# A change to a kernel

A Trainium2 kernel in raw Bass. Each change is traced through the code before it is run; then its result is given, and at the end why.

## The inputs

From the reference program:

~~~python
D_MODEL = 1024
BATCH = 1
SEQ = 256
DEPTH = 1
CHUNK = 64
EPS = 1e-6
GLA_HEADS = 4
GLA_DK = 128
GLA_DV = 128
GLA_LOWRANK = 16
GLA_TAU = 16.0
GLA_QK = GLA_HEADS * GLA_DK
GLA_V = GLA_HEADS * GLA_DV
SGU_GROUPS = 4
SGU_GROUP_DIM = 128
SGU_BLOCK = 128
SGU_W = SGU_GROUPS * SGU_GROUP_DIM
PEER_HEADS = 8
PEER_DKEY = 256
PEER_NKEYS = 128
PEER_TOPK = 16
PEER_EXPERTS = PEER_NKEYS * PEER_NKEYS
PEER_TOKEN_BLOCK = 128
IN_COLS = (GLA_QK, GLA_QK, GLA_V, GLA_V, GLA_LOWRANK, SGU_W, SGU_W, D_MODEL, D_MODEL)
IN_WIDTH = sum(IN_COLS)
GRID_W = 64
CTX_LEN = 256
RET_HEADS = 4
RET_DK = 256
RET_DV = 512
RET_CHUNK = 128
FOURIER_GROUPS = 4
FOURIER_DG = 256
D_FF = 2816
ROPE_BASE = 10000.0
N_MOD = 9
RET_QK = RET_HEADS * RET_DK
RET_V = RET_HEADS * RET_DV
FOURIER_W = FOURIER_GROUPS * FOURIER_DG
IN_COLS_2 = 2 * RET_QK + 2 * RET_V + FOURIER_W + 2 * D_MODEL
_drawn_inputs = setup_inputs
def setup_inputs(seed=0):
    out = dict(first_inputs(seed))
    for name, value in second_inputs(seed + 1).items():
        if name != "x":
            out[name + "_2"] = value
    return out
def setup_inputs(seed=0):
    import zlib
    import numpy as np
    out = dict(_drawn_inputs(seed))
    spreads = {}
    factors = {'gla_norm_g': 3.865,
     'sgu_ln_g': 6.014,
     'sgu_ln_b': 6.093,
     'sgu_b': 3.85,
     'final_g': 2.771,
     'c_ctx_2': 3.789,
     'b_ada_2': 3.154,
     'norm_ffn1_2': 8.0,
     'norm_mix_2': 8.0,
     'ret_gn_w_2': 25.823,
     'norm_ffn2_2': 31.095,
     'norm_final_2': 8.103}
    for name, (base, spread) in spreads.items():
        noise = np.random.default_rng([zlib.crc32(name.encode()), seed]).standard_normal(out[name].shape)
        drawn = base * np.exp(spread * noise) if base else spread * noise
        out[name] = __import__('jax').numpy.asarray(drawn.astype(out[name].dtype))
    for name, factor in factors.items():
        out[name] = (out[name] * factor).astype(out[name].dtype)
    return out
~~~

## The kernel

This version passes the check below. Parts that the changes do not touch are left out, as marked.

~~~python
import concourse.bass as bass
from concourse import mybir
from contextlib import ExitStack
F32 = mybir.dt.float32
F32R = mybir.dt.float32r
U32 = mybir.dt.uint32
ACT = mybir.ActivationFunctionType
ALU = mybir.AluOpType
AXX = mybir.AxisListType.X
P = 128
D = 1024
KB = D // P
# ... lines 13 to 28 left out
PRE = 32
# ... lines 30 to 32 left out
EARLY = 12
OWN = 6
# ... lines 35 to 61 left out
def last_pre(slot):
    return max(c for c in C_PRE if c % 4 == slot)
# ... lines 64 to 70 left out
N_GLA, N_PEER, N_CTX1, N_FINAL, N_FFN1, N_MIX, N_CTXMIX, N_FFN2 = range(8)
# ... lines 72 to 82 left out
class Tally:
    def __init__(self, eng, sem, spacer=None):
        self.eng, self.sem, self.spacer, self.n, self.it, self.per = eng, sem, spacer, 0, None, 0
    def link(self, ins):
        self.n += 1
        ins.then_inc(self.sem, 1)
        self.eng.wait_ge(self.sem, at(self.n, self.per, self.it))
    def apart(self):
        self.eng.sem_inc(self.spacer, 1)
# ... lines 92 to 103 left out
def build(nc, a, out):
    ctx = ExitStack()
    with ctx:
        s = Sems(nc, ctx)
        base = 16512
        place = [0]
        def sb(name, shape, offset=None, dt=F32):
            size = 4
            for d in shape[1:]:
                size *= d
            if offset is None:
                offset = place[0]
            place[0] = offset + (size + 31) // 32 * 32
            return nc.alloc_sbuf_tensor_at(name, shape, dt, offset=base + offset)
# ... lines 118 to 120 left out
        H = sb("H", [P, KB, T])
        AHP = place[0]
        AH = sb("AH", [P, 2, T], dt=F32R)
        AL = sb("AL", [P, 2, T], dt=F32R)
        REG = place[0]
        G = sb("G", [P, NKEYS, T])
        OFF = 192
        HOME = place[0] + OFF
        XHLP = sb("XHLP", [P, 2, KB, T], HOME - 160, dt=F32R)
        XHP, XLP = XHLP[:, 0, :, :], XHLP[:, 1, :, :]
        XHL = sb("XHL", [P, 2, KB, T], HOME, dt=F32R)
        XH, XL = XHL[:, 0, :, :], XHL[:, 1, :, :]
# ... lines 133 to 138 left out
        EPSC = sb("EPSC", [P, 1])
        LGD = sb("LGD", [P, 4, 8])
        CS = sb("CS", [P, KB, 32])
        RTOK = sb("RTOK", [P, 2, TT])
        assert base + place[0] <= nc.sbuf_usable_end
# ... lines 144 to 157 left out
        TMP8 = sb("TMP8", [P, KB, T])
        RMS = sb("RMS", [P, T])
# ... lines 160 to 172 left out
        assert place[0] <= KEEP
        K12T = sb("K12T", [P, 2, P], KEEP)
        QT = sb("QT", [P, 4, T])
        assert place[0] <= REG + 131072
# ... lines 177 to 179 left out
        assert place[0] <= REG + 28672
# ... lines 181 to 184 left out
        assert place[0] <= REG + 28672
# ... lines 186 to 190 left out
        IAU = sb("IAU", [P, 2, TT, PEER_HEADS, TOPK], dt=U32)
        IF = sb("IF", [P, 2, TT, PEER_HEADS, TOPK], dt=U32)
        EQ = sb("EQ", [P, PEER_HEADS, TOPK, TOPK], dt=U32)
        SEL = sb("SEL", [P, 3, TT, PEER_HEADS, TOPK])
# ... lines 195 to 202 stand in the diff
        IOTA = sb("IOTA", [P, P])
        SLT = sb("SLT", [P, 4, T], AHP)
        assert place[0] <= REG
        HX = sb("HX", [P, KB, 2 * T], HOME)
        XH2 = sb("XH2", [P, KB * 2 * T], REG, dt=F32R)
        XL2 = sb("XL2", [P, KB * 2 * T], dt=F32R)
        R2 = place[0]
# ... lines 210 to 218 left out
        assert place[0] <= REG + 131072
# ... lines 220 to 222 left out
        R3 = place[0]
# ... lines 224 to 232 left out
        PTL = sb("PTL", [P, 4, T], place[0] - 4096, dt=F32R)
# ... lines 234 to 236 left out
        KH = sb("KH", [P, 2, 2 * T], place[0] - 4096, dt=F32R)
        MASK = sb("MASK", [P, 2, 2, T])
        ROPE = sb("ROPE", [P, 2, T])
        assert place[0] <= REG + 131072
# ... lines 241 to 243 left out
        assert place[0] <= R3
# ... lines 245 to 250 left out
        assert place[0] <= REG + 131072
# ... lines 252 to 254 left out
        IDENT2 = sb("IDENT2", [P, P], AHP)
# ... lines 256 to 261 left out
        assert place[0] <= REG
        DIAG = sb("DIAG", [P, KB, P], 49152)
        G3B = sb("G3B", [P, D])
        assert place[0] <= 57344
        Y1 = sb("Y1", [P, TT, D], HOME)
        SQT = sb("SQT", [P, TT, D])
        assert place[0] <= HOME + 16384
        HXT = sb("HXT", [P, TT, D], REG + 8192 + OFF)
        LASTG = sb("LASTG", [P, D], REG + 24576 + 512)
        ps = ctx.enter_context(nc.psum_tensor("ps", [P, 8, 512], F32))
        def col(name, k):
            return CL[:, COLS[name] + k:COLS[name] + k + 1]
        X_, C_ = slice(0, T), slice(T, 2 * T)
# ... lines 275 to 279 left out
        hi_ready = s["hi_ready"]
        lo_ready = s["lo_ready"]
        chunk_done = s["chunk_done"]
        ring_evac = s["ring_evac"]
# ... lines 284 to 289 stand in the diff
        U_BRANCH = U_FEAT + 28
        U_WOUT = U_BRANCH + 8
        U_WQ = U_WOUT + 8
        U_PRE = U_WQ + 16
        U_GATES = U_PRE + PRE
        U_PROJ = U_GATES + 16
        U_WOUT2 = U_PROJ + 8
        U_END = U_WOUT2 + 8
        block = ctx.enter_context(nc.Block())
        @block.sync
        def _(sp):
            def load(slot, c, count=0):
                sp.dma_start(RAW[:, slot, :], a["wstream"][c]).then_inc(landed[slot], 16)
            def load_x(q):
                sp.dma_start(H[:, 2 * q:2 * q + 2, :], a["xT"][:, 2 * q:2 * q + 2, :]).then_inc(s[f"x_landed{q}"], 16)
# ... lines 305 to 313 left out
            def load_early(i):
                if i >= 4:
                    sp.wait_ge(s["early_used"], i - 3)
# ... lines 317 to 331 left out
            for c in range(4 * looped, ADA_END):
# ... lines 333 to 343 left out
                if (c - C0["pre"]) % 2 == 0 and 4 <= i < EARLY:
# ... lines 345 to 349 left out
            for tt, half, ready, n in ((0, 0, "out_act", 1), (0, 1, "out_act", 2), (1, 1, "out_dve", 1)):
                d = slice(half * 512, half * 512 + 512)
# ... lines 352 to 355 left out
        def _(pool):
# ... lines 357 to 359 left out
            def add_squares(n, done):
                for k in range(1, KB):
# ... lines 362 to 364 left out
                    pool.tensor_tensor(TMP8[:, 0, :], TMP8[:, 0, :], TMP8[:, k, :], ALU.add).then_inc(s["sq_added"], 1)
            add_squares(N_GLA, 0)
            pool.wait_ge(s["const_landed"], 16 * 11)
            pool.wait_ge(s["sq_added"], KB - 1)
            pool.memset(WST[64:128, :, 0:64], 0.0).then_inc(s["pool_consts"], 1)
            pool.wait_ge(s["pool_consts"], 4)
            pool.memset(CS[:, :, :], 0.0).then_inc(s["cs_zeroed"], 1)
            pool.wait_ge(s["cs_zeroed"], 1)
# ... lines 373 to 378 stand in the diff
                                   ALU.subtract).then_inc(lo_ready, 1)
            add_squares(N_PEER, KB - 1)
            pool.wait_ge(lo_ready, C0["wq"] + 2)
            pool.wait_ge(s["sq_added"], 2 * (KB - 1))
            for c in [*range(C0["wq"] + 2, C0["pre"]), *C_PRE]:
                pool_lo(c)
            pool.wait_ge(chunk_done, last_pre(2) + 1)
            pool.iota(IOTA[:, :], [[1, P]], 0, 0, allow_small_or_imprecise_dtypes=True).then_inc(s["iota_ready"], 1)
# ... lines 387 to 389 left out
            pool.wait_ge(s["act_hots"], UNITS)
            pool_lo(C0["peer"] + 1)
            pool.wait_ge(chunk_done, C0["peer"] + PRE + 3 + 2 * 63 + 1)
# ... lines 393 to 395 left out
            pool.dma_start(IDENT2[:, :], a["ident"]).then_inc(s["tables_landed"], 16)
# ... lines 397 to 407 left out
        def _(act):
# ... lines 409 to 417 left out
            def norm_root(n, rms):
                act.wait_ge(s["norm_sum"], n + 1)
                act.activation(rms, ps[:, NORM_BANK[n], 0:T], ACT.Sqrt, bias=EPSC[:, 0:1],
                               scale=1.0 / D).then_inc(s["norm_rms"], 1)
            def norm_round(n, k, tmp, xh, shift=None):
# ... lines 423 to 425 left out
                else:
                    ins = act.activation(xh[:, k, :], tmp[:, k, :], ACT.Identity, bias=shift(k))
# ... lines 428 to 437 left out
            act.activation(RMS[:, 0:1], EPSC[:, 0:1], ACT.Copy)
            act.wait_ge(s["cols_landed"], 16)
            for q in range(4):
                act.wait_ge(s[f"x_landed{q}"], 16)
                for k in range(2 * q, 2 * q + 2):
                    act.activation(XRA[:, 0, k, :], H[:, k, :], ACT.Copy, scale=col("norm1", k)).then_inc(s["xra_hi"], 1)
                split_hi(q)
            for k in range(KB):
                norm_square(N_GLA, k, H, TMP8)
            for c in range(2, 13):
                split_hi(c + 2)
                if c == 4:
                    norm_root(N_GLA, RMS[:, :])
                if c in (5, 8, 12):
                    n = {5: 0, 8: 1, 12: 2}[c]
                    act.wait_ge(chunk_done, 4 * n + 4)
                    act.wait_ge(s["rtok_ready"], 1)
                    for tt in range(TT):
# ... lines 456 to 463 stand in the diff
                    split_hi(C0["feat"] + 3)
                    act.wait_ge(s["const_landed"], 16 * 11)
                    act.wait_ge(s["z_ready"], 1)
                    act.activation(LGD[:, 1, :], LGD[:, 0, :], ACT.Abs)
                    step.link(act.activation(LG1[:, :, :], ps[:, 4:6, :], ACT.Abs))
                    split_hi(C0["feat"] + 4)
                    act.activation(LGD[:, 1, :], LGD[:, 1, :], ACT.Exp, scale=-1.0)
                    step.link(act.activation(LG1[:, :, :], LG1[:, :, :], ACT.Exp, scale=-1.0))
                    act.activation(LG1[:, :, :], LG1[:, :, :], ACT.Ln, bias=ONES[:, 0:1]).then_inc(s["ln_ready"], 1)
                    act.activation(LGD[:, 2, :], LGD[:, 1, :], ACT.Ln, bias=ONES[:, 0:1]).then_inc(s["lgd_ready"], 1)
                elif round_ == 1:
                    act.wait_ge(s["sgu_var"], 1)
                    act.activation(MV[:, :, 1:2], MV[:, :, 1:2], ACT.Sqrt, bias=EPSC[:, 0:1]).then_inc(s["sgu_std"], 1)
                elif round_ == 2:
# ... lines 478 to 481 left out
                elif round_ == 4:
                    act.wait_ge(s["o_ready"], 1)
                    o_ps = ps[:, 4:6, :].rearrange("p b (h t) -> p (b h) t", t=T)
                    act.activation(OG[:, :, :], o_ps, ACT.Copy, scale=float(P) ** -0.5).then_inc(s["og_ready"], 1)
                    act.activation(SQ2[:, :, :], o_ps, ACT.Square, scale=float(P) ** -0.5).then_inc(s["og_sq"], 1)
                elif round_ == 5:
                    act.wait_ge(s["og_sum"], 1)
                    act.activation(RMS2[:, :, :], ps[:, 6:8, :].rearrange("p b (h t) -> p (b h) t", t=T), ACT.Sqrt,
                                   bias=EPSC[:, 0:1], scale=1.0 / P).then_inc(s["og_rms"], 1)
            for n, func in enumerate((ACT.Copy, ACT.Silu, ACT.Gelu_apprx_tanh) + 4 * (ACT.Sigmoid,)):
                for j in range(4):
# ... lines 493 to 496 left out
                    act.activation(PROJ[:, 4 * n + j, :], ps[:, (U_FEAT + j) % 4, 0:T], func).then_inc(ring_evac, 1)
# ... lines 498 to 508 left out
            def merged_hi(m):
                act.wait_ge(s["mg_ready"], m + 1)
                act.activation(XH[:, m, :], MG[:, m, :], ACT.Copy).then_inc(s["m_hi"], 1)
# ... lines 512 to 516 left out
            def raw_hi(m):
                act.wait_ge(ring_evac, U_WOUT + m + 1)
                act.activation(XRP[:, 0, m, :], H[:, m, :], ACT.Copy, scale=col("norm2", m)).then_inc(s["xrp_hi"], 1)
            for m in range(KB):
                split_hi(C0["wout"] + m + 2)
                if m:
                    raw_hi(m - 1)
                    norm_square(N_PEER, m - 1, H, TMP8)
            raw_hi(KB - 1)
            norm_square(N_PEER, KB - 1, H, TMP8)
            def scores(i):
                act.wait_ge(s["scores_ready"], i + 5)
                act.wait_ge(s["rtok_ready"], 2)
                for tt in range(TT):
                    ins = act.activation(SC[:, i, tt, :], ps[:, 4 + i % 4, tt * P:tt * P + P], ACT.Copy,
                                         scale=RTOK[:, 1, tt:tt + 1])
                ins.then_inc(s["sc_ready"], 1)
            act.sem_inc(s["sc_ready"], 4)
            for i in range(16):
                split_hi(C0["wq"] + i + 2)
                if i == 3:
                    for k in range(5):
                        norm_round(N_PEER, k, TMP8, XHP)
                act.wait_ge(chunk_done, C0["wq"] + i + 1)
                act.wait_ge(s["scores_ready"], i + 1)
                act.activation(QT[:, i % 4, :], ps[:, (U_WQ + i) % 4, 0:T], ACT.Copy).then_inc(ring_evac, 1)
                if i == 4:
                    for k in range(5, KB):
                        norm_round(N_PEER, k, TMP8, XHP)
                if i == 0:
                    norm_root(N_PEER, RMS[:, :])
                for done in ((), (), (), (0, 1), (2, 3))[i] if i < 5 else (i - 1,):
# ... lines 549 to 554 stand in the diff
                    split_hi(C_PRE[i + 2])
                act.wait_ge(chunk_done, c + 1)
                act.activation(G[:, PRE_ROW + i, :], ps[:, (U_PRE + i) % 4, 0:T],
                               ACT.Gelu_apprx_tanh).then_inc(ring_evac, 1)
# ... lines 559 to 561 left out
                if i == PRE - 5:
                    act.wait_ge(s["slots_turned"], 1)
                    act.activation(SLT[:, 0:2, :], ps[:, 4, :].rearrange("p (a t) -> p a t", t=T), ACT.Copy)
                    act.activation(SLT[:, 2, :], ps[:, 5, 0:T], ACT.Copy)
                    act.activation(SLT[:, 3, :], ps[:, 5, 0:T], ACT.Copy, scale=-1.0).then_inc(s["slots_ready"], 1)
                for g in range(EARLY_GROUPS):
                    if i == AFTER[4 * g + 3] + 1:
# ... lines 569 to 594 stand in the diff
                act.wait_ge(s["onehot_used"], n + 3)
                act.activation(G[:, 0:PRE_ROW, 8 * n:8 * n + 8],
                               ps[:, 2 * (n % 2):2 * (n % 2) + 2, :].rearrange("p b (t i) -> p i (b t)", t=4)[:, 0:PRE_ROW, :],
                               ACT.Copy).then_inc(s["g_ready"], 1)
# ... lines 599 to 606 left out
            PQ = PC + PRE
            def pre_hi(i, it=None):
# ... lines 609 to 611 left out
                dst = AH[:, i % 2, :] if it is None else AH[:, i % 2, :].unsqueeze(1)
                act.activation(dst, src, ACT.Copy).then_inc(s["a_hi"], 1)
            def expert_hi(e, it=None):
# ... lines 615 to 617 left out
                dst = AH[:, e % 2, :] if it is None else AH[:, e % 2, :].unsqueeze(1)
# ... lines 619 to 627 left out
            with act.Fori(0, PRE // 4 - 1) as it:
# ... lines 629 to 631 left out
            for i in range(PRE - 3, PRE):
                split_hi(PC + 4 + i)
                if i < PRE - 1:
# ... lines 635 to 658 left out
            for e in range(CTX_E, NE - 2):
# ... lines 660 to 665 left out
                elif i == 2:
                    norm_root(N_CTX1, RMS5[:, C_])
                elif i in (5, 6):
# ... lines 669 to 679 left out
            norm(N_FINAL, H, TMP16[:, :, X_], RMS5[:, X_], None, (s["peer_added"], lambda k: k // 2 + 1))
            split_hi(C0["up1"] + 2)
            split_hi(C0["up1"] + 3)
            def ffn(n, up, down, width):
                def up_block(f, i0, it=None, ahead=True):
# ... lines 685 to 693 left out
                    act.activation(dst, HT[:, f, 0:width].unsqueeze(1), ACT.Copy).then_inc(s["ffn_hi"], 1)
# ... lines 695 to 726 left out
            with act.Fori(0, RH) as it:
# ... lines 728 to 737 left out
                for j in range(5, 8):
                    split_hi(HC + j + 2, it, 12)
                    if j == 6:
                        act.wait_ge(s["p_ready"], it + 1)
                        act.activation(EF[:, :, :], DIST[:, 0, :, :], ACT.Exp, scale=LGD[:, 3, bass.ds(it, 1)]).then_inc(s["decay_exp"], 1)
                        act.activation(EB[:, :, :], DIST[:, 1, :, :], ACT.Exp, scale=LGD[:, 3, bass.ds(it + RH, 1)]).then_inc(s["decay_exp"], 1)
# ... lines 744 to 758 left out
                act.activation(OMV[:, :, 1:2], OMV[:, :, 1:2], ACT.Sqrt, bias=EPSC[:, 0:1]).then_inc(s["o_std"], 1)
                act.wait_ge(s["yt_ready"], at(2, 1, it))
                act.activation(YRH[:, bass.ds(it * 4, 4), :], YT[:, :, :], ACT.Copy).then_inc(s["yr_hi"], 1)
            def gate(i, it=None):
                act.wait_ge(chunk_done, at(C0["gates"] + i + 1, 4, it))
                dst = GS[:, i:i + 1, :] if it is None else GS[:, bass.ds(it * 4 + i, 1), :]
                act.activation(dst, ps[:, (U_GATES + i) % 4, 0:T].unsqueeze(1), ACT.Sigmoid).then_inc(ring_evac, 1)
# ... lines 766 to 798 left out
            norm(N_FFN2, HX[:, :, X_], TMP16[:, :, X_], RMS5[:, X_], XH2_8, (ring_evac, lambda k: U_WOUT2 + k + 1),
# ... lines 800 to 804 left out
            def square(tt, half):
                d = slice(half * 512, half * 512 + 512)
# ... lines 807 to 809 left out
            def root(tt):
                act.wait_ge(s["y_squared"], 2 * tt + 2)
                act.wait_ge(s["y_bias"], tt + 1)
                act.activation(SROOT[:, tt, :], SSUM[:, tt, 1:2], ACT.Sqrt, bias=SBIAS[:, tt, :],
                               scale=1.0 / D).then_inc(s["y_root"], 1)
            def scaled(tt, half):
                d = slice(half * 512, half * 512 + 512)
                act.wait_ge(s[f"y_gain{tt}"], half + 1)
                act.wait_ge(s["y_inverse"], tt + 1)
                act.activation(Y1[:, tt, d], Y1[:, tt, d], ACT.Copy, scale=SROOT[:, tt, :]).then_inc(s["out_act"], 1)
# ... lines 820 to 831 left out
        def _(dve):
# ... lines 833 to 838 left out
            def norm_inverse(n, rms):
                dve.wait_ge(s["norm_rms"], n + 1)
                step.link(dve.reciprocal(rms, rms))
# ... lines 842 to 844 left out
            def tokens_copy(n, bank, at0):
                dve.wait_ge(s["rtok_turned"], n + 1)
                r = ps[:, bank, at0:at0 + 2 * TT].rearrange("p (t o) -> p t o", t=TT)
                dve.tensor_copy(RTOK[:, n, :].unsqueeze(2), r[:, :, 0:1]).then_inc(s["rtok_ready"], 1)
                dve.wait_ge(s["rms_inverse"], n + 1)
            def norm_scale(n, k, src, dst, rms, gain):
                dve.scalar_tensor_tensor(dst[:, k, :], src[:, k, :], gain(k), rms,
                                         ALU.mult, ALU.mult).then_inc(s["norm_out"], 1)
            def norm_rest(n, k, tmp, xh, xl, shift):
                dve.wait_ge(s["norm_hi"], SPLIT_NORM[n] * KB + k + 1)
                if shift is None:
                    ins = dve.tensor_tensor(xl[:, k, :], tmp[:, k, :], xh[:, k, :].bitcast(F32), ALU.subtract)
                else:
                    ins = dve.scalar_tensor_tensor(xl[:, k, :], tmp[:, k, :], shift(k), xh[:, k, :].bitcast(F32),
                                                   ALU.add, ALU.subtract)
                ins.then_inc(s["norm_lo"], 1)
            def norm(n, src, tmp, rms, xh, xl, gain, shift=None):
                norm_inverse(n, rms)
                for k in range(KB):
                    norm_scale(n, k, src, tmp, rms, gain)
                    if xh is not None and k:
                        norm_rest(n, k - 1, tmp, xh, xl, shift)
                if xh is not None:
                    norm_rest(n, KB - 1, tmp, xh, xl, shift)
            dve.sem_inc(ring_evac, U_FEAT)
            for q in range(4):
                for k in range(2 * q, 2 * q + 2):
                    dve.wait_ge(s["xra_hi"], k + 1)
                    dve.scalar_tensor_tensor(XRA[:, 1, k, :], H[:, k, :], col("norm1", k), XRA[:, 0, k, :].bitcast(F32),
# ... lines 874 to 891 stand in the diff
            def glu(round_, j):
                if (round_, j) == (0, 1):
                    dve.wait_ge(s["tok_ready"], 3)
                    for tt in range(TT):
                        ins = dve.bn_stats(ST6[:, tt, :], SV[:, tt, :])
                    step.link(ins)
# ... lines 898 to 900 left out
                elif (round_, j) == (0, 3):
# ... lines 902 to 907 left out
                elif (round_, j) == (1, 1):
                    dve.wait_ge(s["sgu_std"], 1)
                    step.link(dve.reciprocal(MV[:, :, 1:2], MV[:, :, 1:2]))
# ... lines 911 to 913 left out
                    step.link(ins)
                elif (round_, j) == (1, 2):
# ... lines 916 to 918 left out
                    step.link(ins)
                elif (round_, j) == (1, 3):
# ... lines 921 to 923 left out
                elif (round_, j) == (2, 1):
                    dve.wait_ge(s["exs_ready"], 1)
                    dve.tensor_tensor(KT[:, :, :], KT[:, :, :], EXS[:, :, :], ALU.mult).then_inc(s["kdec_ready"], 1)
                elif round_ == 3 and j < 3:
                    if j == 0:
                        dve.wait_ge(s["kv_ready"], 1)
                        dve.wait_ge(s["exs_ready"], 2)
                        step.link(dve.tensor_copy(ST[:, 0, :], ps[:, 4, :]))
                    c = j + 1
                    for h in range(HEADS):
                        hs = slice(h * P, h * P + P)
                        ins = dve.scalar_tensor_tensor(ST[:, c, hs], ST[:, c - 1, hs], DEC[:, h, c:c + 1],
                                                       ps[:, 4 + c, hs], ALU.mult, ALU.add)
                    if c < NCK - 1:
                        step.link(ins)
                    else:
                        ins.then_inc(s["state_ready"], 1)
                elif (round_, j) in ((5, 1), (5, 2), (5, 3), (6, 0)):
# ... lines 942 to 944 left out
                    dve.wait_ge(ring_evac, U_FEAT + 8)
                    step.link(dve.reciprocal(RMS2[:, h, :], RMS2[:, h, :]))
                    step.link(dve.tensor_tensor(OG[:, h, :], OG[:, h, :], RMS2[:, h, :], ALU.mult))
                    step.link(dve.scalar_tensor_tensor(OG[:, h, :], OG[:, h, :], col("gla", h), PROJ[:, 4 + h, :],
# ... lines 949 to 951 left out
                elif (round_, j) == (6, 1):
                    dve.wait_ge(s["mixed_ready"], 1)
                    dve.wait_ge(ring_evac, U_FEAT + 12)
# ... lines 955 to 970 left out
            def merged_lo(m):
                dve.wait_ge(s["m_hi"], m + 1)
                dve.tensor_tensor(XL[:, m, :], MG[:, m, :], XH[:, m, :].bitcast(F32),
                                  ALU.subtract).then_inc(s["m_lo"], 1)
            for m in range(KB):
                split_lo(C0["branch"] + m + 2)
                dve.wait_ge(chunk_done, C0["branch"] + m + 1)
                dve.tensor_tensor(TMPM[:, :, :], ps[:, (U_BRANCH + m) % 4, :].rearrange("p (b t) -> p b t", b=2),
                                  gates[:, :, m, :], ALU.mult).then_inc(ring_evac, 1)
                dve.wait_ge(ring_evac, U_BRANCH + m + 1)
# ... lines 981 to 989 left out
            for m in range(KB):
                split_lo(C0["wout"] + m + 2)
                dve.wait_ge(chunk_done, C0["wout"] + m + 1)
                dve.tensor_tensor(H[:, m, :], ps[:, (U_WOUT + m) % 4, 0:T], H[:, m, :], ALU.add).then_inc(ring_evac, 1)
# ... lines 994 to 996 left out
            tokens_inverse(N_PEER, RMS[:, :])
            tokens_copy(N_PEER, 7, T)
            for k in range(KB):
                norm_scale(N_PEER, k, H, TMP8, RMS[:, :], lambda k: col("norm2", k))
                if k:
                    norm_rest(N_PEER, k - 1, TMP8, XHP, XLP, None)
            norm_rest(N_PEER, KB - 1, TMP8, XHP, XLP, None)
            def top(heads):
# ... lines 1005 to 1009 left out
                step.link(ins)
# ... lines 1011 to 1014 left out
                step.link(ins)
# ... lines 1016 to 1018 left out
                step.link(ins)
# ... lines 1020 to 1022 left out
                for u, h in enumerate(heads):
                    for rows, columns, at0 in ((slice(0, TALL), slice(0, TOPK), 0),
                                               (slice(TALL, TOPK), slice(0, SHORT), TALL * TOPK)):
                        shape = [P, TT, rows.stop - rows.start, columns.stop]
                        dst = CAND[:, u, :, at0:at0 + shape[2] * shape[3]].rearrange("p t (a b) -> p t a b", b=shape[3])
                        ins = dve.tensor_tensor(dst, V16[:, u, 0, :, rows].unsqueeze(3).to_broadcast(shape),
                                                V16[:, u, 1, :, columns].unsqueeze(2).to_broadcast(shape), ALU.add)
                step.link(ins)
# ... lines 1031 to 1033 left out
                step.link(ins)
# ... lines 1035 to 1038 left out
                step.link(ins)
# ... lines 1040 to 1042 left out
                step.link(ins)
# ... lines 1044 to 1046 left out
                for u, h in enumerate(heads):
                    ins = dve.tensor_tensor(IF[:, :, :, h, :], I16[:, u, :, :, :],
                                            IOTA16[:, :].unsqueeze(1).unsqueeze(1).to_broadcast([P, 2, TT, TOPK]),
                                            ALU.bitwise_or)
                step.link(ins)
            dve.wait_ge(s["iota_ready"], 1)
# ... lines 1053 to 1058 left out
            for tt in range(TT):
                ins = dve.tensor_copy(GSUM[:, tt, :].unsqueeze(2), VAL[:, tt, :, 0:1])
            step.link(ins)
            for tt in range(TT):
                ins = dve.tensor_tensor(VAL[:, tt, :, :], VAL[:, tt, :, :],
                                        GSUM[:, tt, :].unsqueeze(2).to_broadcast(full), ALU.subtract)
            ins.then_inc(s["vals_ready"], 1)
            step.link(dve.tensor_scalar(LOW[:, :, :, :], CIU[:, :, :, :], 6, None, ALU.logical_shift_right))
            dve.tensor_scalar(IAU[:, 0, :, :, :], LOW[:, :, :, :], -2, 4, ALU.mult, ALU.add)
            step.link(dve.tensor_scalar(IAU[:, 1, :, :, :], LOW[:, :, :, :], -12, 15, ALU.mult, ALU.add))
            dve.tensor_tensor(IAU[:, 0, :, :, :], CIU[:, :, :, :], IAU[:, 0, :, :, :], ALU.logical_shift_right)
            step.link(dve.tensor_tensor(IAU[:, 1, :, :, :], CIU[:, :, :, :], IAU[:, 1, :, :, :], ALU.bitwise_and))
            step.link(dve.scalar_tensor_tensor(IAU[:, 0, :, :, :], LOW[:, :, :, :], -12, IAU[:, 0, :, :, :],
                                               ALU.mult, ALU.add))
            step.link(dve.tensor_scalar(IAU[:, :, :, :, :], IAU[:, :, :, :, :], 7, None, ALU.logical_shift_left))
            for sd in range(2):
                for tt in range(TT):
                    step.link(dve.tensor_tensor(EQ[:, :, :, :], IAU[:, sd, tt, :, :].unsqueeze(3).to_broadcast(big),
                                                IF[:, sd, tt, :, :].unsqueeze(2).to_broadcast(big), ALU.bitwise_xor))
                    step.link(dve.tensor_reduce(SEL[:, sd, tt, :, :], EQ[:, :, :, :], AXX, ALU.min))
            dve.wait_ge(s["val_exp"], 1)
            step.link(dve.tensor_reduce(GSUM[:, :, :], VAL[:, :, :, :], AXX, ALU.add))
            step.link(dve.reciprocal(GSUM[:, :, :], GSUM[:, :, :]))
            for tt in range(TT):
                ins = dve.tensor_tensor(SEL[:, 2, tt, :, :], VAL[:, tt, :, :],
# ... lines 1084 to 1102 stand in the diff
                dve.wait_ge(s["g_ready"], n + 3)
                g = G[:, PRE_ROW:NKEYS, 8 * n:8 * n + 8]
                rows = ps[:, 2 * (n % 2):2 * (n % 2) + 2, :].rearrange("p b (t i) -> p i (b t)", t=4)
                dve.tensor_tensor(g, rows[:, PRE_ROW:NKEYS, :], g, ALU.mult).then_inc(s["gm_ready"], 1)
# ... lines 1107 to 1116 left out
            dve.wait_ge(ring_evac, U_GATES)
# ... lines 1118 to 1125 left out
            bada = CL[:, COLS["bada"]:COLS["bada"] + MODB].unsqueeze(2).to_broadcast([P, MODB, 2])
            step.link(dve.tensor_tensor(MOD[:, :, :], MOD[:, :, :], bada, ALU.add))
# ... lines 1128 to 1131 left out
            PQ = PC + PRE
            def expert(e, it=None):
# ... lines 1134 to 1136 left out
                dve.tensor_tensor(g, ps[:, q, 0:T].unsqueeze(1), g, ALU.mult).then_inc(s["gated_ready"], 1)
# ... lines 1138 to 1144 left out
            def expert_lo(e, it=None):
                row_lo(PRE + e, e, it)
            pre_lo(0)
            for n, name in enumerate(("ffn1", "mix", "ffn2")):
                sc = MOD[:, 24 * n + 8:24 * n + 16, :]
                dve.scalar_tensor_tensor(SCG[:, n, :, :], sc, 1.0,
                                         CL[:, COLS[name]:COLS[name] + KB].unsqueeze(2).to_broadcast([P, KB, 2]),
                                         ALU.add, ALU.mult)
            dve.tensor_scalar(GH[:, 0, :, :], MOD[:, 16:24, :], 0.5, None, ALU.mult)
            step.link(dve.tensor_scalar(GH[:, 1, :, :], MOD[:, 64:72, :], 0.5, None, ALU.mult))
            split_lo(PC + 4)
            pre_lo(1)
            with dve.Fori(0, PRE // 4 - 1) as it:
# ... lines 1158 to 1160 left out
            for i in range(PRE - 3, PRE):
                split_lo(PC + 4 + i)
                if i < PRE - 1:
# ... lines 1164 to 1183 left out
            for e in range(CTX_E, NE - 2):
# ... lines 1185 to 1188 left out
                elif i in (4, 5):
                    for k in range(4 * (i - 4), 4 * (i - 4) + 4):
                        norm_scale(N_CTX1, k, CTX, tmp_c, RMS5[:, C_], lambda k: SCG[:, 0, k, 1:2])
                elif i in (6, 7):
                    for k in range(4 * (i - 6), 4 * (i - 6) + 4):
                        norm_rest(N_CTX1, k, tmp_c, XH2_16[:, :, C_], XL2_16[:, :, C_], lambda k: MOD[:, k, 1:2])
# ... lines 1195 to 1337 left out
            with dve.Fori(0, 2) as it:
                for j in range(4):
# ... lines 1340 to 1343 left out
                    dve.tensor_tensor(TMP2[:, :, :].unsqueeze(2),
                                      ps[:, (U_PROJ + j) % 4, :].rearrange("p (b o t) -> p b o t", b=2, o=1),
                                      gates, ALU.mult).then_inc(ring_evac, 1)
                    dve.wait_ge(ring_evac, at(U_PROJ + j + 1, 4, it))
# ... lines 1348 to 1353 left out
            with dve.Fori(0, 2) as it:
                for j in range(4):
# ... lines 1356 to 1358 left out
                    dve.scalar_tensor_tensor(HX[:, m, 0:T], ps[:, (U_WOUT2 + j) % 4, 0:T].unsqueeze(1),
                                             MOD[:, bass.ds(it * 4 + (40 + j), 1), 0], HX[:, m, 0:T],
                                             ALU.mult, ALU.add).then_inc(ring_evac, 1)
# ... lines 1362 to 1408 left out
        def _(pe):
            def split_ready(c, it=None, n=0):
                pe.wait_ge(lo_ready, at(split_index(c) + 1, n, it))
            def bank_free(u, it=None, n=4):
                if u >= 4:
                    pe.wait_ge(ring_evac, at(u - 3, n, it))
# ... lines 1415 to 1452 left out
            def raw_sum(n):
                pe.wait_ge(s["sq_added"], (n + 1) * (KB - 1))
                pe.matmul(ps[:, NORM_BANK[n], 0:T], ONES[:, :], TMP8[:, 0, :], start=True, stop=True).then_inc(s["norm_sum"], 1)
# ... lines 1456 to 1475 left out
            def glu(round_):
# ... lines 1477 to 1515 left out
                elif round_ == 6:
# ... lines 1517 to 1519 left out
                    for b in range(2):
                        rows = BS[0:1, 2 * b * P:2 * b * P + 2 * P].rearrange("o (g t) -> o g t", g=2).unsqueeze(2)
                        pe.matmul(ps[:, 4 + b, :].rearrange("p (g n t) -> p g n t", g=2, n=TT), ONES[0:1, :],
                                  rows.to_broadcast([1, 2, TT, P]), start=True, stop=False, skip_group_check=True)
# ... lines 1524 to 1529 left out
            for n in range(7):
                if n:
                    glu(n)
                for j in range(4):
                    bank_free(U_FEAT + 4 * n + j)
                    feature_chunk(C0["feat"] + 4 * n + j, ps[:, (U_FEAT + j) % 4, 0:T], XH, XL)
                    if (n, j) == (0, 0):
                        glu(0)
            for j in range(KB):
# ... lines 1539 to 1541 left out
                for k in range(KB):
                    if j == 0 and k % 4 == 0:
                        pe.wait_ge(s["y_lo"], k // 4 + 1)
                    w = slice(k * P, k * P + P)
# ... lines 1546 to 1549 left out
            with pe.Fori(0, 2) as it:
                for j in range(4):
                    bank_free(U_WOUT + j, it)
                    feature_chunk(C0["wout"] + j, ps[:, (U_WOUT + j) % 4, 0:T], XH, XL, it, 4,
                                  parts=None if j else s["m_lo"])
            def scores(i):
                pe.wait_ge(ring_evac, U_WQ + i + 1)
# ... lines 1557 to 1565 left out
            for i in range(16):
# ... lines 1567 to 1571 left out
                elif i == 2:
# ... lines 1573 to 1577 left out
            def mod_chunk(i):
                c, bank = C_ADA[i], 6 + (i // 4) % 2
                if i < EARLY:
                    weights, used = ADB[:, i % 4, :], s["early_used"]
# ... lines 1582 to 1587 left out
                for group in range(4):
                    half, kk = divmod(group, 2)
                    rows, w0 = slice(32 * group, 32 * group + 32), kk * 512 + half * 256
# ... lines 1591 to 1604 left out
            for i in range(PRE):
                if i == AFTER[0]:
                    pe.wait_ge(s["sc_ready"], 16 + 4)
                if i == PRE - 4:
# ... lines 1609 to 1612 left out
                                               SEL[:, n, tt, :, :].rearrange("p h k -> p (h k)"), IDP[:, :])
                    ins.then_inc(s["slots_turned"], 1)
                bank_free(U_PRE + i)
                feature_chunk(C_PRE[i], ps[:, (U_PRE + i) % 4, 0:T], XHP, XLP)
# ... lines 1617 to 1632 stand in the diff
                    mod_chunk(done)
                    done += 1
                if n in TURN_UNIT:
                    turn_row(TURN_UNIT.index(n))
# ... lines 1637 to 1639 left out
            def up_wide(e, c, it=None):
                split_ready(c, it, 8)
                both = ps[:, e % 4, :].rearrange("p (a t) -> p a t", a=2)
                for k in range(KB):
                    w = slice(k * P, k * P + P)
# ... lines 1645 to 1649 left out
            def down(e, p, c, it=None, n=8, first=False, last=False):
                split_ready(c, it, n)
                pe.wait_ge(s["a_lo"], at(p + 1, 4, it))
                for tt in range(TT):
                    for half in range(2):
                        t, d = slice(tt * P, tt * P + P), slice(half * 512, half * 512 + 512)
# ... lines 1656 to 1660 left out
            PQ = PC + PRE
# ... lines 1662 to 1667 left out
            with pe.Fori(0, PRE // 4 - 1) as it:
                for i in range(1, 5):
                    down(i, i, PC + 2 + i, it, 4)
            for i in range(PRE - 3, PRE):
                down(i, i, PC + 2 + i)
            def pair(e, it=None):
# ... lines 1674 to 1676 left out
                down(e, PRE + e, PQ + 3 + 2 * e, it)
# ... lines 1678 to 1690 left out
            def context_up(j):
                split_ready(C0["up1"] + j)
                for k in range(KB):
                    w = slice(k * P, k * P + P)
# ... lines 1695 to 1721 left out
            def hidden(c, k, it=None, first=False, last=False):
                split_ready(c, it, 4)
                kk = slice(k, k + 1) if it is None else bass.ds(it * 4 + k, 1)
# ... lines 1725 to 1748 left out
            def head(it, first=False, last=False):
# ... lines 1750 to 1763 left out
                for jt in range(4):
                    for d in range(2):
                        keys = slice(jt * P, jt * P + P)
# ... lines 1767 to 1774 left out
                for tt in range(TT):
                    for jt in range(4):
                        rows = slice(tt * P, tt * P + P)
# ... lines 1778 to 1786 left out
                for v in range(4):
                    for tt in range(TT):
                        t0 = (v % 2) * T + tt * P
                        ins = pe.transpose(ps[:, 6 + v // 2, t0:t0 + P], ON[:, tt, v * P:v * P + P], IDENT2[:, :])
# ... lines 1791 to 1807 left out
            pe.wait_ge(ring_evac, U_PROJ)
# ... lines 1809 to 1844 left out
            pe.wait_ge(ring_evac, U_WOUT2 + 5)
            norm_sum(N_FFN2, TMP16[:, :, X_])
            pe.wait_ge(ring_evac, U_END)
            for tt in range(TT):
                for m in range(KB):
# ... lines 1850 to 1855 stand in the diff
            def down2(k, tt, half):
                c, t, d = C0["down2"] + k, slice(tt * P, tt * P + P), slice(half * 512, half * 512 + 512)
                dst = ps[:, 4 + 2 * tt + half, :]
                pe.matmul(dst, HIDH[:, k, t], WH[:, c % 4, d], start=(k == 0), stop=False)
# ... lines 1860 to 1875 left out
def lay_out(x):
# ... lines 1877 to 1894 left out
    parts += [up[PRE_ROW:NKEYS], ada[EARLY:]]
# ... lines 1896 to 1916 left out
    parts += [ada[:EARLY]]
    stream = np.concatenate(parts, axis=0)
    assert stream.shape == (NCH + EARLY, P, 1024)
# ... lines 1920 to 1973 left out
~~~

## The check

Each version is built for the chip and then run in the instruction-level simulator with its race detector on. The run must end, and the outputs must be finite and agree with the reference within bounds. A version can fail by a data race, a semaphore race, a deadlock, NaN or inf, wrong values, a read of memory that it has not written, or a refusal by the build. The simulator fills memory that was never written with NaN and refuses most reads of bytes that still belong to an earlier tile. The race detector takes semaphore waits and drains, with what follows from them, as order. Queue order serves between TensorE's matmuls and transposes, except in the row-tile case below; on another engine it does not order a compute instruction's write after an earlier compute instruction's read, whatever the distance. It also counts as data races, when nothing orders them, two engines on one PSUM bank and 32-partition quadrant, reads included; two matmuls from different row tiles of one tiling mode into one bank and quadrant; and two Pool instructions in which different Q7 cores both read or both write the same 16 partitions, the cores being counted from each operand's start partition. A wait on an engine's compute instruction covers its earlier compute instructions. Most reads of SBUF or PSUM bytes last written under another tensor's name are refused, padding included.

## Change 1, to the kernel above

~~~diff
--- before.py
+++ after.py
@@ -195,8 +195,11 @@
         GSUM = sb("GSUM", [P, TT, PEER_HEADS])
         IOTA16 = sb("IOTA16", [P, TOPK], dt=U32)
         ADB = sb("ADB", [P, 4, 1024])
+        IOTA0 = sb("IOTA0", [P, P])
         assert place[0] <= REG + (PRE_ROW - 16) * 1024
         assert place[0] <= REG + PRE_ROW * 1024
+        OJ_FIRST = sb("OJF", [P, 8, P], place[0] - 512 - 16384)
+        OI_FIRST = sb("OIF", [P, 8, P])
         OJ = [sb("OJ0", [P, 8, P], 16384 + 3 * 4096), sb("OJ1", [P, 8, P], 16384)]
         OI = [sb("OI0", [P, 8, P], 32768 + 3 * 4096), sb("OI1", [P, 8, P], 32768)]
         MROW = sb("MROW", [P, 2, 256], 32768 + 2 * 4096)
@@ -284,6 +287,17 @@
         ADA_END = C0["peer"]
         def split_index(c):
             return c if c < C0["ada"] else c - (MODB - EARLY)
+        def hot_tiles(n):
+            return (OJ_FIRST, OI_FIRST, IOTA0) if n == 0 else (OJ[(n - 1) % 2], OI[(n - 1) % 2], IOTA)
+        def hots_free(eng, n):
+            if n == 0:
+                eng.wait_ge(s["early_used"], EARLY)
+                eng.wait_ge(s["iota_ready"], 2)
+            elif n < 3:
+                eng.wait_ge(chunk_done, last_pre((3, 0)[n - 1]) + 1)
+                eng.wait_ge(s["iota_ready"], 3)
+            else:
+                eng.wait_ge(s["onehot_used"], n + 1)
         def early_row(g):
             return G[:, PRE_ROW - 16 + 2 * g:PRE_ROW - 14 + 2 * g, P:2 * P]
         U_ALR, U_FEAT = 3, 4
@@ -373,6 +387,8 @@
             pool.wait_ge(ring_evac, U_WOUT)
             pool.iota(IOTA16[:, :], [[NKEYS, TOPK]], 0, 0, allow_small_or_imprecise_dtypes=True).then_inc(s["iota_ready"], 1)
             pool.wait_ge(s["iota_ready"], 1)
+            pool.iota(IOTA0[:, :], [[1, P]], 0, 0, allow_small_or_imprecise_dtypes=True).then_inc(s["iota_ready"], 1)
+            pool.wait_ge(s["iota_ready"], 2)
             def pool_lo(c):
                 pool.wait_ge(hi_ready, split_index(c) + 1)
                 pool.tensor_tensor(WL[:, c % 4, :], RAW[:, c % 4, :], WH[:, c % 4, :].bitcast(F32),
@@ -456,8 +472,8 @@
                         ins = act.activation((KT, VT, SV)[n][:, tt, :], ps[:, 4 + 2 * (n % 2) + tt, :],
                                              (ACT.Copy, ACT.Copy, ACT.Gelu_apprx_tanh)[n], scale=RTOK[:, 0, tt:tt + 1])
                     ins.then_inc(s["tok_ready"], 1)
-                if 5 <= c < 9:
-                    for k in range(2 * (c - 5), 2 * (c - 5) + 2):
+                if 6 <= c < 10:
+                    for k in range(2 * (c - 6), 2 * (c - 6) + 2):
                         norm_round(N_GLA, k, TMP8, XH)
             def glu(round_):
                 if round_ == 0:
@@ -549,6 +565,18 @@
                     scores(done)
             split_hi(C0["pre"] + 2)
             scores(15)
+            def hots(n):
+                hots_free(act, n)
+                _, hot, iota = hot_tiles(n)
+                for t in range(OWN, 8):
+                    own = slice(8 * n + t, 8 * n + t + 1)
+                    ins = act.activation(hot[:, t, :], iota[:, :], ACT.Abs, bias=SLT[:, 0, own], scale=-1.0)
+                step.link(ins)
+                for t in range(OWN, 8):
+                    own = slice(8 * n + t, 8 * n + t + 1)
+                    ins = act.activation(hot[:, t, :], hot[:, t, :], ACT.Relu, bias=SLT[:, 2, own],
+                                         scale=SLT[:, 3, own])
+                ins.then_inc(s["act_hots"], 1)
             for i in range(PRE):
                 c = C_PRE[i]
                 if i and i + 2 < PRE:
@@ -569,26 +597,11 @@
                         act.wait_ge(s["early_used"], 4 * g + 4)
                         act.activation(early_row(g), ps[:, 6 + g % 2, 0:256].rearrange("p (i j) -> p i j", i=2),
                                        ACT.Copy).then_inc(s["mrow_ready"], 1)
-            def hots(n):
-                q = n % 2
-                if n < 2:
-                    act.wait_ge(chunk_done, last_pre((3, 0)[n]) + 1)
-                else:
-                    act.wait_ge(s["onehot_used"], n + 1)
-                for t in range(OWN, 8):
-                    own = slice(8 * n + t, 8 * n + t + 1)
-                    ins = act.activation(OI[q][:, t, :], IOTA[:, :], ACT.Abs, bias=SLT[:, 0, own], scale=-1.0)
-                step.link(ins)
-                for t in range(OWN, 8):
-                    own = slice(8 * n + t, 8 * n + t + 1)
-                    ins = act.activation(OI[q][:, t, :], OI[q][:, t, :], ACT.Relu, bias=SLT[:, 2, own],
-                                         scale=SLT[:, 3, own])
-                ins.then_inc(s["act_hots"], 1)
+                if i == PRE - 3:
+                    act.wait_ge(s["slots_ready"], 1)
+                    hots(0)
             PC = C0["peer"]
             act.sem_inc(s["g_ready"], 2)
-            act.wait_ge(s["iota_ready"], 2)
-            act.wait_ge(s["slots_ready"], 1)
-            hots(0)
             for n in range(UNITS):
                 if n + 1 < UNITS:
                     hots(n + 1)
@@ -874,18 +887,17 @@
                                              ALU.mult, ALU.subtract).then_inc(s["xra_lo"], 1)
                 split_lo(q)
             for c in range(2, 13):
+                if 6 <= c < 10:
+                    for k in range(2 * (c - 6), 2 * (c - 6) + 2):
+                        norm_scale(N_GLA, k, H, TMP8, RMS[:, :], lambda k: col("norm1", k))
                 split_lo(c + 2)
                 if c == 4:
                     tokens_inverse(N_GLA, RMS[:, :])
                 if c == 5:
                     tokens_copy(N_GLA, 1, 0)
-                if 5 <= c < 9:
-                    for k in range(2 * (c - 5), 2 * (c - 5) + 2):
-                        norm_scale(N_GLA, k, H, TMP8, RMS[:, :], lambda k: col("norm1", k))
-                        if k:
-                            norm_rest(N_GLA, k - 1, TMP8, XH, XL, None)
-                if c == 8:
-                    norm_rest(N_GLA, KB - 1, TMP8, XH, XL, None)
+                if 7 <= c < 11:
+                    for k in range(2 * (c - 7), 2 * (c - 7) + 2):
+                        norm_rest(N_GLA, k, TMP8, XH, XL, None)
             dve.wait_ge(s["pool_consts"], 4)
             dve.wait_ge(chunk_done, C0["alr"] + 1)
             dve.tensor_copy(ALR[0:16, :], ps[0:16, 3, 0:T]).then_inc(s["alr_ready"], 1)
@@ -1084,19 +1096,16 @@
                                         GSUM[:, tt, :].unsqueeze(2).to_broadcast(full), ALU.mult)
             ins.then_inc(s["sel_ready"], 1)
             dve.wait_ge(s["slots_ready"], 1)
-            dve.wait_ge(s["iota_ready"], 2)
             wide = [P, 8, P]
             def onehots(n):
-                q, tok = n % 2, slice(8 * n, 8 * n + 8)
-                if n < 2:
-                    dve.wait_ge(chunk_done, last_pre((3, 0)[n]) + 1)
-                else:
-                    dve.wait_ge(s["onehot_used"], n + 1)
-                dve.tensor_tensor(OJ[q][:, :, :], IOTA[:, :].unsqueeze(1).to_broadcast(wide),
+                tok = slice(8 * n, 8 * n + 8)
+                plain, hot, iota = hot_tiles(n)
+                hots_free(dve, n)
+                dve.tensor_tensor(plain[:, :, :], iota[:, :].unsqueeze(1).to_broadcast(wide),
                                   SLT[:, 1, tok].unsqueeze(2).to_broadcast(wide), ALU.is_equal)
                 for t in range(OWN):
                     own = slice(8 * n + t, 8 * n + t + 1)
-                    ins = dve.tensor_scalar(OI[q][:, t, :], IOTA[:, :], SLT[:, 0, own], SLT[:, 2, own],
+                    ins = dve.tensor_scalar(hot[:, t, :], iota[:, :], SLT[:, 0, own], SLT[:, 2, own],
                                             ALU.is_equal, ALU.mult)
                 ins.then_inc(s["onehot_ready"], 1)
             def gated_rows(n):
@@ -1617,16 +1626,18 @@
                 if i in AFTER:
                     mod_chunk(done)
                     done += 1
-            pe.wait_ge(ring_evac, U_GATES)
             pe.sem_inc(s["onehot_used"], 2)
             for n in range(UNITS):
                 q = n % 2
+                plain, hot, _ = hot_tiles(n)
+                if n < 2:
+                    pe.wait_ge(ring_evac, U_GATES - 2 + 2 * n)
                 pe.wait_ge(s["onehot_ready"], n + 1)
                 pe.wait_ge(s["act_hots"], n + 1)
                 pe.wait_ge(s["g_ready"], n + 1)
                 pe.wait_ge(s["gm_ready"], n + 1)
                 for t in range(8):
-                    ins = pe.matmul(ps[:, 2 * q + t // 4, (t % 4) * P:(t % 4) * P + P], OJ[q][:, t, :], OI[q][:, t, :],
+                    ins = pe.matmul(ps[:, 2 * q + t // 4, (t % 4) * P:(t % 4) * P + P], plain[:, t, :], hot[:, t, :],
                                     start=True, stop=True)
                 ins.then_inc(s["onehot_used"], 1)
                 while done < ada_through(n):
@@ -1850,6 +1861,8 @@
                     ins = pe.transpose(ps[:, 4 + 2 * tt + m // 4, (m % 4) * P:(m % 4) * P + P],
                                        HX[:, m, tt * P:tt * P + P], IDENT2[:, :])
             ins.then_inc(s["hx_turned"], 1)
+            for _ in range(10):
+                pe.matmul(ps[:, 3, 0:P], IDENT2[:, :], IDENT2[:, :], start=True, stop=True)
             ffn(1, C0["up2"], C0["down2"], T, XH2_8, XL2_8)
             pe.wait_ge(s["hxt_act"], 1)
             pe.wait_ge(s["hxt_dve"], 1)
~~~

### Trace

1. Inventory, in diff order.
- Layout: `IOTA0` (512 B) after `ADB`; `OJF` and `OIF` (4096 B each) at `place[0] - 512 - 16384`.
- Helpers: `hot_tiles(n)` and `hots_free(eng, n)` on `early_used`, `iota_ready`, `chunk_done`, `onehot_used`.
- Pool: a second iota, `iota_ready` 2; `IOTA` becomes 3.
- ScalarE: GLA `norm_round` moves from c = 5..8 to 6..9.
- ScalarE: `hots` is defined before the pre loop; `hots(0)` runs at i == PRE-3; old waits go.
- VectorE: GLA `norm_scale` at c = 6..9, `norm_rest` at 7..10.
- VectorE: `onehots` uses the helpers.
- TensorE: the `U_GATES` wait becomes `U_GATES - 2 + 2 * n` for n < 2; operands renamed.
- TensorE: ten matmuls of `IDENT2` into bank 3 before `ffn(1, ...)`.

2. Layout. ADB is 4·1024·4 = 16384 B and IOTA0 is 512 B, so `place[0] - 512 - 16384` is ADB's start. OJF covers ADB slot 0, OIF slot 1, and IOTA0 lies past both. Both asserts follow IOTA0, so it stays below row PRE_ROW-16, where `early_row` begins. The total cannot be formed because lines 186 to 190 are left out. OJ, OI and MROW have explicit offsets and do not shift; IOTA follows MROW as before.

3. Can unit 0's tiles hit live ADB data? `hots_free` waits `early_used >= EARLY`, 12. Only chunks i < 12 read ADB, and each load must have landed before the matmul that consumed it. Count 12 therefore puts all reads and DMA writes before the tiles. Every element is then written: VectorE fills OJF and OIF t = 0..5, ScalarE t = 6, 7. TensorE waits for both `onehot_ready` and `act_hots`, which closes this one.

4. IOTA0 writer and readers. Pool writes it after `ring_evac >= U_WOUT` and `iota_ready >= 1`; both readers wait for 2. Pool waits for 2 before anything later, so IOTA's increment can only be the third, and units 1 and 2 wait for 3. The VectorE wait of 1 for IOTA16 still has one producer. Which older tensors used the IOTA0 bytes is in left-out lines; nothing printed shows one still live. The iota form is the same as the two existing ones.

5. Can the G write strike these tiles too soon? `G[:, 0:PRE_ROW, 0:8]` crosses ADB's span at unit 0. ScalarE waits `onehot_used >= 3`. The PE adds 2 first, so 3 means unit 0's last matmul completed, which itself followed both hot signals. Reads of IOTA0, OJF and OIF all precede it.

6. Rotation. Unit 1 uses OJ[0], OI[0] (slot 3) with `last_pre(3)`; unit 2 uses OJ[1], OI[1] (slot 0) with `last_pre(0)`. Unit 3 reuses slot 3 and waits for 4 = 2 + units 0 and 1. Unit 17 uses index 0, last used by unit 15, whose completion makes 18 = n + 1. Last unit 31 uses index 0, last used by unit 29, giving 32. Unit 31 now ends in slot 3 rather than slot 0. ScalarE's final in-loop wait is 34, all units complete. The splits in lines 599 to 606 are left out and cannot be checked.

7. PSUM banks. U_FEAT = 4, U_BRANCH = 32, U_WOUT = 40, U_WQ = 48, U_PRE = 64, U_GATES = 96. Pre chunks 28..31 use banks 0..3. Unit 0 writes banks 0 and 1 after count 94, so chunks 28 and 29 are evacuated. ScalarE may still read banks 2 and 3 for chunks 30 and 31; different banks do not collide. Unit 1 writes banks 2 and 3 after 96. Middle units are paced by `g_ready` and `gm_ready` n + 1, as before.

8. Does ScalarE stall at i = 29? It has issued the evacuation of chunk 29 (count 94) and split chunk 31. It needs `early_used` 12, from mod chunk 11 at AFTER[11]. The evacuation of group 2 requires AFTER[11] + 1 <= 31, so AFTER[11] <= 30. Chunk 30 needs `ring_evac` 91 and weights already split at i = 28. Mod chunk 11 is in group 2 on bank 6, whose previous group 0 was evacuated earlier in the loop. `slots_ready` was raised at i = 27. There is no cycle. Conversely the PE at unit 0 needs `act_hots` 1, which waits on nothing after chunk 31.

9. Mod chunks after unit 0: chunk 12 is group 3 on bank 7, last read by early group 1. That read precedes ScalarE's i = 29, so `act_hots` 1 covers it. Group 4 on bank 6 follows early group 2; its guard is in left-out lines 1582 to 1587 and the matching increment is `mrow_ready`.

10. GLA rounds. At c = 6 VectorE scales k = 0, 1 before `split_lo(8)`; ScalarE does `split_hi(8)` then `norm_round` 0, 1. At c = 7 VectorE scales 2, 3, does `split_lo(9)`, then rests 0, 1, needing `norm_hi` 2 from ScalarE's c = 6. At c = 10 it rests 6, 7, needing 8 from c = 9. ScalarE's c = 8 wait of `chunk_done` 8 needs `split_lo(7)`, issued at c = 5; c = 12 needs chunk 11, split at c = 9. The inverse is waited for in `tokens_copy` at c = 5, before the first scale. All eight k occur once, so the counts hold.

11. Dummy matmuls. Bank 3's last ring use is chunk U_WOUT2 + 7, and `ring_evac >= U_END` precedes. Could the FFN2 norm root be reading bank 3? `norm_sum(N_FFN2)` follows a wait of U_WOUT2 + 5, which frees chunk 4's bank, 0, while bank 3 would need + 8; the table itself is left out. The transposes use banks 4 to 7 and `hx_turned` was attached before. IDENT2 is fp32 in SBUF, already read by those transposes, and 128 columns fit one bank. Later FFN writes are also TensorE, and the Trainium skill (PSUM — Partial Sum Buffer) says matmuls start and complete in program order. `start=True` leaves no stale sum to add to.

12. Forecast: no certain fault appears. The riskiest new access is the unit 0 tile write over ADB, closed by `eng.wait_ge(s["early_used"], EARLY)`. The residual risk is an older tenant of IOTA0's bytes, and next the unprinted splits around the last unit. The version should pass.

Verdict before the run: it passes the check (chance of passing: 77 in 100).

### Result

The version passed the check.

## Why change 1 passed

A near version failed with a data race:

~~~text
PsumBankConflict: PSUM bank conflict (core 0): Activation READ(ps) and the earlier PE WRITE(ps) both use PSUM bank 0, partitions 0-31, and nothing orders them: the earlier instruction is PE instruction #10654 and engine Activation is only synchronized with PE instructions through #10636.
Prior Instruction I-12394 :  PE Matmult out=[dt.float32@ps_set:[[4096, 128], [1, 128]]] in=[dt.float32@IDENT2_170_set:[[128, 128], [1, 128]], dt.float32@IDENT2_170_set:[[128, 128], [1, 128]]] start_tensor_calc=True stop_tensor_calc=True tile_size=(128, 128) tile_position=(0, 0) 
[cut]
~~~

From that version to this one:

~~~diff
--- before.py
+++ after.py
@@ -1863,5 +1863,5 @@
             ins.then_inc(s["hx_turned"], 1)
             for _ in range(10):
-                pe.matmul(ps[:, U_END % 4, 0:P], IDENT2[:, :], IDENT2[:, :], start=True, stop=True)
+                pe.matmul(ps[:, 3, 0:P], IDENT2[:, :], IDENT2[:, :], start=True, stop=True)
             ffn(1, C0["up2"], C0["down2"], T, XH2_8, XL2_8)
             pe.wait_ge(s["hxt_act"], 1)
~~~

The break came closest at the ten added matmuls, issued with no wait between the transposes and `ffn(1, ...)`. `norm_root` reads `ps[:, NORM_BANK[n], 0:T]` on ScalarE after waiting only for `norm_sum`, so it can still run while the PE continues.

In the near version the target was `ps[:, U_END % 4, 0:P]`. U_END is 128, so that is bank 0. The message names PE WRITE and Activation READ on bank 0, with both inputs `IDENT2`. The reader is likely the N_FFN2 root: `pe.wait_ge(ring_evac, U_WOUT2 + 5)` before `norm_sum(N_FFN2, ...)` frees exactly bank 0. The message does not name the reading line, and NORM_BANK is left out.

Nothing in the block orders that read. `ring_evac >= U_END` counts ring evacuations, and the root is not one. `ps[:, 3, 0:P]` moves the writes to bank 3, whose last ring chunk, U_WOUT2 + 7, that same wait covers; the transposes use banks 4 to 7.

The deciding rule is stated by the check and the message: two engines on one bank and quadrant need an order. The Trainium skill (PSUM — Partial Sum Buffer) reports such overlaps as errors on trn2. The near version on a chip: not run.

The trace in hindsight. The forecast was right. Step 11 decided it: it asked whether the FFN2 root reads the target bank, and tied the U_WOUT2 + 5 wait to bank 0. The near run supports that reading, although the table stayed unprinted.

Step 3 is loosely worded in "VectorE fills OJF and OIF t = 0..5, ScalarE t = 6, 7", where the slice range holds for OIF alone: VectorE writes all eight slices of OJF, and ScalarE writes only OIF's 6 and 7. Its conclusion stands.

Step 12 ranked the ADB overlay as the riskiest access; the near failure lay in the dummy matmuls instead. The doubts over IOTA0's older tenant (step 4) and the splits in lines 599 to 606 (step 6) rested on left-out lines; the pass settles them for the simulator. Step 9 leaned on unprinted AFTER values.

To carry over. When filler matmuls are added to keep the PE busy, check their PSUM bank against every reader on another engine, including a norm root that the ring's evacuation semaphore does not count.
